# A change to a kernel

A Trainium2 kernel in Tile. Each change is traced through the code before it is run; then its result is given, and at the end why.

## The inputs

From the reference program:

~~~python
D_MODEL = 1024
BATCH = 1
SEQ = 256
DEPTH = 2
N_MIXERS = 2
N_MLA_LAYERS = (DEPTH + 1) // 2
N_DIFF_LAYERS = DEPTH // 2
MLA_NOPE = 128
MLA_ROPE = 64
MLA_V = 128
MLA_HEADS = D_MODEL // MLA_V
MLA_Q_LORA = 384
MLA_KV_LORA = 256
MLA_ROPE_THETA = 10000.0
DIFF_HEAD_DIM = 64
DIFF_HEADS = D_MODEL // (2 * DIFF_HEAD_DIM)
DIFF_ROT_DIM = DIFF_HEAD_DIM // 4
ROPE_THETA = 500000.0
D_FF = 4 * D_MODEL
Q_BLOCK = 128
DEEPNORM_ALPHA = (2 * DEPTH) ** 0.25
DEEPNORM_BETA = (8 * DEPTH) ** -0.25
LN_EPS = 1e-5
RMS_EPS = 1e-6
N_MEM = 256
D_MIX = D_MODEL
XA_HEADS = 4
XA_HEAD_DIM = D_MODEL // 16
D_XA = XA_HEADS * XA_HEAD_DIM
D_TOK = D_MIX - D_XA
CONV_WIDTH = 3
ML_HEADS = 4
ML_HEAD_DIM = D_TOK // ML_HEADS
ML_CHUNK = 64
QK_CONV_WIDTH = 4
D_FF_2 = 256 * int(math.ceil(8 * D_MODEL / 3 / 256))
DEEPNORM_ALPHA_2 = (2.0 * DEPTH) ** 0.25
DEEPNORM_BETA_2 = (8.0 * DEPTH) ** -0.25
N_CONV_LAYERS = (DEPTH + 1) // 2
N_MLSTM_LAYERS = DEPTH // 2
D_IN_CONV = 3 * D_TOK + D_XA
def setup_inputs(seed=0):
    out = dict(first_inputs(seed))
    for name, value in second_inputs(seed + 1).items():
        if name != "x":
            out[name + "_2"] = value
    return out
def setup_inputs(seed=0):
    import zlib
    import numpy as np
    out = dict(_drawn_inputs(seed))
    spreads = {}
    factors = {'mla_q_norm': 8.0,
     'mla_kv_norm': 8.0,
     'diff_lambda_q1': 2.986,
     'diff_lambda_q2': 8.0,
     'diff_subln': 8.0,
     'head_norm_g_2': 8.0}
    for name, (base, spread) in spreads.items():
        noise = np.random.default_rng([zlib.crc32(name.encode()), seed]).standard_normal(out[name].shape)
        drawn = base * np.exp(spread * noise) if base else spread * noise
        out[name] = __import__('jax').numpy.asarray(drawn.astype(out[name].dtype))
    for name, factor in factors.items():
        out[name] = (out[name] * factor).astype(out[name].dtype)
    return out
~~~

## The kernel

This version passes the check below. Parts that the changes do not touch are left out, as marked.

~~~python
import math
from contextlib import ExitStack
import concourse.bass as bass
import concourse.tile as tile
from concourse import mybir
from concourse._compat import with_exitstack
F32 = mybir.dt.float32
F32R = mybir.dt.float32r
BF = mybir.dt.bfloat16
I32 = mybir.dt.int32
AF = mybir.ActivationFunctionType
OP = mybir.AluOpType
AXX = mybir.AxisListType.X
S, D = 256, 1024
ALPHA = 4.0 ** 0.25
LN_EPS, RMS_EPS = 1e-5, 1e-6
LAMBDA_INIT = 0.8 - 0.6 * math.exp(-0.3)
NEG = -1e30
TWO_PI = 2.0 * math.pi
# ... lines 20 to 27 stand in the diff
def two_blocks(ctx, tc, widths, wts, x_tok, pos, cst_in, rows_in, ln_in, out):
    nc = tc.nc
    V, A, G, PE, SP = nc.vector, nc.scalar, nc.gpsimd, nc.tensor, nc.sync
    cst_p = ctx.enter_context(tc.tile_pool(name="cst", bufs=1))
    b8_p = ctx.enter_context(tc.tile_pool(name="b8", bufs=N_B8))
    b4_p = ctx.enter_context(tc.tile_pool(name="b4", bufs=N_B4))
    s2_p = ctx.enter_context(tc.tile_pool(name="s2", bufs=N_S2))
    sm_p = ctx.enter_context(tc.tile_pool(name="sm", bufs=4))
    ps_p = ctx.enter_context(tc.tile_pool(name="ps", bufs=8, space=bass.MemoryType.PSUM))
    ctx.enter_context(tc.manual_schedule())
    def b8(dt=F32):
        return b8_p.tile([128, 2048], dt, name="b8", tag="b8")
    def t4(dt=F32):
        return b4_p.tile([128, 1024], dt, name="b4", tag="b4")
    def s2(dt=F32):
        return s2_p.tile([128, 520], dt, name="s2", tag="s2")
    def bank():
# ... lines 45 to 51 stand in the diff
            self.h, self.lo, self.uses = h, lo, uses
        def view(self, k):
            self.h, self.lo = kn(self.h, k), kn(self.lo, k)
            return self
        def used(self):
            self.uses -= 1
            if self.uses == 0:
                st["live"] -= 1
    def load():
        while st["load"] < len(widths) and len(loaded) < N_RAW:
            n, own = widths[st["load"]]
            r = b8()
            SP.dma_start(r[:, :n], bass.AP(tensor=wts.tensor, offset=wts.offset + st["off"], ap=[[n, 128], [1, n]]))
            loaded.append((r, n, own))
            st["load"] += 1
            st["off"] += 128 * n
    def cut(r, n, h, lo):
        A.activation(h, r[:, :n], AF.Copy)
        V.tensor_tensor(lo, r[:, :n], h, op=OP.subtract)
    def split_next():
        if not loaded or not loaded[0][2] or st["live"] >= st["limit"]:
            return False
        r, n, _ = loaded.pop(0)
        h, lo = b8(F32R)[:, :n], b8(F32R)[:, :n]
        cut(r, n, h, lo)
        st["live"] += 1
# ... lines 78 to 86 stand in the diff
        while not ready:
            load()
            assert split_next(), ("no room", st)
        load()
        w = ready.pop(0)
        assert w.h.shape[1] == n, (w.h.shape, n, st)
        w.uses = uses
        st["next"] += 1
        return w
    def nxt_into(n, h, lo):
        load()
        assert not ready and not loaded[0][2]
        r, m, _ = loaded.pop(0)
        assert m == n
        cut(r, n, h, lo)
        st["next"] += 1
        load()
    due = []
    def defer(n, fn):
        due.append([n, fn])
        return due[-1]
# ... lines 108 to 121 left out
    def flush():
        while due:
            for d in due:
                d[0] -= 1
            for d in [d for d in due if d[0] <= 0]:
                due.remove(d)
                d[1]()
    def kn(t, k):
        return t.rearrange("p (k n) -> p k n", k=k)
# ... lines 131 to 139 left out
    ident = cst[:, C_ID:C_ID + 128]
# ... lines 141 to 147 left out
    X = [t4(), t4()]
# ... lines 149 to 151 left out
        SP.dma_start(rows, bass.AP(tensor=rows_in.tensor, offset=rows_in.offset, ap=[[0, 128], [1, R_HN]]))
    def split(h, lo, src):
        A.activation(h, src, AF.Copy)
        V.tensor_tensor(lo, src, h, op=OP.subtract)
    def mm_ws(o, wh, wl, xh, xl, nk, c0, first=True):
# ... lines 157 to 165 left out
    def rsqrt(y, v, scale, eps, n):
        ve, v2, t = sm(n), sm(n), sm(n)
        V.tensor_scalar(ve, v, scale, eps, op0=OP.mult, op1=OP.add)
        V.tensor_scalar(y.bitcast(I32), ve.bitcast(I32), -0.5, float(0x5F3759DF), op0=OP.mult, op1=OP.add)
        V.tensor_scalar(v2, ve, -0.5, None, op0=OP.mult)
        for _ in range(3):
            if n == 1:
                V.scalar_tensor_tensor(t, y, v2, y, op0=OP.mult, op1=OP.mult)
            else:
                V.tensor_tensor(t, y, y, op=OP.mult)
                V.tensor_tensor(t, t, v2, op=OP.mult)
            V.scalar_tensor_tensor(y, t, 1.5, y, op0=OP.add, op1=OP.mult)
    ln_i = [0]
    def ln_params():
        i = ln_i[0]
        ln_i[0] += 1
        g = b8()
# ... lines 183 to 197 stand in the diff
            V.scalar_tensor_tensor(r[:, c], r[:, c], rs, b[:, c], op0=OP.mult, op1=OP.add)
        return r
    def to_k(y, n, t, xh, xl):
        for c in range(0, n, 4):
            m = min(4, n - c)
            pt = bank().rearrange("p (k n) -> p k n", k=4)[:, :m]
            for k in range(m):
                PE.transpose(pt[:, k], y[:, (c + k) * 128:(c + k + 1) * 128], ident)
            split(xh[:, c:c + m, t * 128:(t + 1) * 128], xl[:, c:c + m, t * 128:(t + 1) * 128], pt)
    class Proj:
# ... lines 208 to 211 left out
        def unit(self, t, w, k0):
# ... lines 213 to 215 left out
                k = k0 + j
                self.seen[t] += 1
                mm_xs([(self.acc[t][n], j * 1024 + n * 512, 512) for n in range(2)], self.ah(k, t), self.al(k, t),
                      w.h, w.lo, self.seen[t] == 1, self.seen[t] == self.nk)
# ... lines 220 to 229 stand in the diff
            if t and late:
                force(late)
            y = layer_norm(X[t], pr.acc[t], res, eps, g, b)
            Y.append(y)
# ... lines 234 to 242 stand in the diff
            if k not in got:
                got[k] = nxt(2048)
            return got[k]
        return [((lambda k=k: get(k)), k) for k in ks]
    def unit_xs(o, c0, n, xh, xl, w, t, k0, k1, nk):
        tb = slice(t * 128, (t + 1) * 128)
        for k in range(k0, k1):
            mm_xs([(o, c0, n)], xh[:, k, tb], xl[:, k, tb], w.h[:, k - k0], w.lo[:, k - k0], k == 0, k == nk - 1)
        w.used()
        tick()
    def unit_ws(o, w, xh, xl, nk, c0):
        mm_ws(o, w.h, w.lo, xh, xl, nk, c0)
        w.used()
        tick()
    def ffn(X, xh, xl, late, npairs, glu, last=False):
        st["limit"] = 6
        def act(hf, a, u):
            if glu:
                sg = s2()[:, :512]
# ... lines 262 to 270 left out
        def head():
            tiles = []
            m = 2 if glu else 4
            for t in range(2):
                if t:
                    force(late)
                for q in range(2):
# ... lines 278 to 287 left out
                    def turn(hf=hf, q=q, t=t, tb=slice(t * 128, (t + 1) * 128)):
                        p2 = kn(bank(), 4)[:, :m]
                        for c in range(m):
                            PE.transpose(p2[:, c], hf[:, c * 128:(c + 1) * 128], ident)
                        for c in range(m // 2):
                            p = m // 2 * q + c
                            if t == 0:
                                H[p] = halves()
                            split(H[p][:, 0, :, tb], H[p][:, 1, :, tb], p2[:, 2 * c:2 * c + 2])
                    defer(2, turn)
        def up(p):
# ... lines 299 to 305 left out
            hf = kn(s2()[:, :512], 2)
            act(hf, pts[0], pts[-1])
            H[p] = halves()
            split(H[p][:, 0], H[p][:, 1], hf)
        pr = None
        head()
        for p in range(2 if glu else 4, npairs):
            up(p)
            if p == 4:
                flush()
            if p >= 4:
                pr = pr or Proj(lambda k, t: H[k // 2][:, 0, k % 2, t * 128:(t + 1) * 128],
                                lambda k, t: H[k // 2][:, 1, k % 2, t * 128:(t + 1) * 128], 2 * npairs)
                w = nxt(2048)
                for t in range(2):
                    pr.unit(t, w, 2 * (p - 4))
        res, eps = (2 * ALPHA, 4 * LN_EPS) if glu else (ALPHA, LN_EPS)
        units = tail_units([2 * p for p in range(npairs - 4, npairs)])
        return finish(pr, units, units, X, res, eps, last)
# ... lines 325 to 333 stand in the diff
        for j in range(2):
            unit_ws(pt[:, j], w, mh, ml, 8, j * 128)
        A.activation(kT, pt, AF.Copy)
        w = nxt(2048).view(8)
        pt = kn(bank(), 2)
        for mb in range(2):
            unit_xs(pt[:, mb], 0, 256, mh, ml, w, mb, 0, 8, 8)
        A.activation(v, pt, AF.Copy)
        MEM.append((kT, v))
    ang = cst_p.tile([128, 2, 40], F32, name="ang")
    cs = cst_p.tile([128, 2, 2, 40], F32, name="cs")
    def reduce_angle(dst, src, turn, period):
# ... lines 346 to 349 left out
        n = s2()[:, :80].rearrange("p (a b) -> p a b", a=2)
        V.tensor_scalar(n, src, 1.0 / period, turn, op0=OP.mult, op1=OP.add)
        V.tensor_scalar(n, n, 12582912.0, None, op0=OP.add)
        V.tensor_scalar(n, n, 12582912.0, None, op0=OP.subtract)
# ... lines 354 to 356 left out
    def rope_tables():
        posf = sm(2)
        V.tensor_copy(posf, posi)
        for t in range(2):
            V.tensor_scalar(ang[:, t], cst[:, C_INVF:C_INVF + 40], posf[:, t:t + 1], None, op0=OP.mult)
        reduce_angle(ang, ang, 0.0, 1024 * TWO_PI)
        for q in range(2):
            an = s2()[:, :80].rearrange("p (a b) -> p a b", a=2)
            reduce_angle(an, ang, 0.25 if q == 0 else 0.0, TWO_PI)
            if q == 0:
                V.tensor_scalar(an, an, math.pi / 2, None, op0=OP.add)
            V.tensor_scalar(an, an, 3.1415925, -3.1415925, op0=OP.min, op1=OP.max)
            A.activation(cs[:, q], an, AF.Sin)
    def rope(dst, src, t, c0, n, heads):
        cos = cs[:, 0, t, None, c0:c0 + n].to_broadcast([128, heads, n])
        sin = cs[:, 1, t, None, c0:c0 + n].to_broadcast([128, heads, n])
        a = s2()[:, :heads * 2 * n].rearrange("p (h q n) -> p h q n", h=heads, q=2)
        b = s2()[:, :heads * 2 * n].rearrange("p (h q n) -> p h q n", h=heads, q=2)
        V.tensor_tensor(a[:, :, 0], src[:, :, 0], cos, op=OP.mult)
        V.tensor_tensor(a[:, :, 1], src[:, :, 1], cos, op=OP.mult)
        V.tensor_tensor(b[:, :, 0], src[:, :, 1], sin, op=OP.mult)
        V.tensor_tensor(b[:, :, 1], src[:, :, 0], sin, op=OP.mult)
        V.tensor_tensor(dst[:, :, 0], a[:, :, 0], b[:, :, 0], op=OP.subtract)
        V.tensor_tensor(dst[:, :, 1], a[:, :, 1], b[:, :, 1], op=OP.add)
    def softmax_parts(banks, scale, sizes):
        n = len(banks)
        mx, ss = sm(n), sm(n)
        for i, s in enumerate(banks):
            V.reduce_max(mx[:, i:i + 1], s, axis=AXX)
        V.tensor_scalar(mx, mx, -scale, None, op0=OP.mult)
        for i, (s, p) in enumerate(zip(banks, sizes)):
            A.activation(p, s, AF.Exp, bias=mx[:, i:i + 1], scale=scale, accum_out=ss[:, i:i + 1])
        V.reciprocal(ss, ss)
        return ss
    def mla(X):
        xh, xl = x0h, x0l
        pq, pk = [bank() for _ in range(2)], [bank() for _ in range(2)]
        def dq_unit(t, w, k):
            tb = slice(t * 128, (t + 1) * 128)
            mm_xs([(pq[t][:, :384], 0, 384), (pk[t][:, :320], 384, 320)], xh[:, k, tb], xl[:, k, tb],
                  w[0], w[1], k == 0, k == 7)
        for k in range(2):
            w = nxt(704)
            for t in range(2):
                dq_unit(t, (w.h, w.lo), k)
                w.used()
# ... lines 403 to 429 stand in the diff
        qpe = kn(qpe[:, :1024], 4)
        def turn_c():
            for c in range(5):
                pt = bank()[:, :256]
                for t in range(2):
                    PE.transpose(pt[:, t * 128:(t + 1) * 128], c_t[t][:, c * 128:(c + 1) * 128], ident)
# ... lines 436 to 448 stand in the diff
            qr = t4()[:, :512]
            def turn_q(qr=qr, t=t):
                p2 = kn(bank(), 4)
                for c in range(4):
                    PE.transpose(p2[:, c], qr[:, c * 128:(c + 1) * 128], ident)
                A.activation(qpe[:, :, t * 128:(t + 1) * 128], p2, AF.Copy)
            unit_xs(pt, 0, 512, ch, cl, w, t, 0, 3, 3)
            rope(qr.rearrange("p (h q n) -> p h q n", h=8, q=2), pt.rearrange("p (h q n) -> p h q n", h=8, q=2),
                 t, 0, 32, 8)
            defer(4, turn_q)
        qn, kk, v = kn(b8(), 8), kn(b8(), 8), kn(b8(), 2)
        for i in range(2):
            w = nxt(1536, 4).view(3)
            for hp in range(2):
                pt = kn(bank(), 2)
                for j in range(2):
                    unit_ws(pt[:, j], w, ch, cl, 3, (2 * hp + j) * 128)
                A.activation(qn[:, 4 * i + 2 * hp:4 * i + 2 * hp + 2], pt, AF.Copy)
        w = nxt(2048, 4).view(2)
        for hp in range(4):
# ... lines 469 to 475 left out
        scale = 192.0 ** -0.5
        oh, ol = kn(b8(F32R), 8), kn(b8(F32R), 8)
        P, T, O = {}, {}, {}
        def scores(h):
            if h >= 8:
                return
            hp, j = divmod(h, 2)
# ... lines 483 to 491 left out
            ss = softmax_parts([sc[:, :128], sc[:, 128:]], scale, [p[:, :128], p[:, 128:]])
# ... lines 493 to 501 left out
        def values(h):
            hp, j = divmod(h, 2)
            if j == 0:
                O[hp] = kn(bank(), 2)
            hc = slice(h * 128, (h + 1) * 128)
# ... lines 507 to 511 left out
        w = nxt(2048).view(2)
        for t in range(2):
            tb = slice(t * 128, (t + 1) * 128)
            pt = [bank(), bank()]
            for k in range(2):
                mm_xs([(pt[n], n * 512, 512) for n in range(2)], ch[:, 3 + k, tb], cl[:, 3 + k, tb],
# ... lines 518 to 520 left out
            for n in range(2):
                A.activation(v[:, t, n * 512:(n + 1) * 512], pt[n], AF.Copy)
            scores(1 + t)
        st["limit"] = 4
        pr = Proj(lambda k, t: oh[:, k, t * 128:(t + 1) * 128], lambda k, t: ol[:, k, t * 128:(t + 1) * 128], 8)
        units = tail_units([0, 2, 4, 6])
        for h in range(8):
            turn_p(h)
            scores(h + 3)
            if h % 2 and h >= 3:
# ... lines 531 to 536 stand in the diff
        lam, pr = sm(4), s2()[:, :128]
        V.tensor_tensor(pr, rows[:, R_LAM:R_LAM + 128], rows[:, R_LAM + 128:R_LAM + 256], op=OP.mult)
        V.reduce_sum(lam[:, 0:2], pr.rearrange("p (a b) -> p a b", a=2), axis=AXX)
        A.activation(lam[:, 0:2], lam[:, 0:2], AF.Exp)
        V.tensor_tensor(lam[:, 2:3], lam[:, 1:2], lam[:, 0:1], op=OP.subtract)
        nlam = sm_p.tile([128, 1], F32, name="nlam", bufs=1)
        V.tensor_scalar(nlam, lam[:, 2:3], LAMBDA_INIT, None, op0=OP.subtract)
        subs = sm_p.tile([128, 1], F32, name="subs", bufs=1)
        V.tensor_scalar(subs, cst[:, C_SUB:C_SUB + 1], 1.0 - LAMBDA_INIT, None, op0=OP.mult)
        qT, kT, v = kn(b8(), 8), kn(b8(), 8), kn(b8(), 2)
        def done(n, t, pt):
            if n >= 4:
                A.activation(v[:, t, (n - 4) * 512:(n - 3) * 512], pt, AF.Copy)
                return
            qs = s2()[:, :512]
            A.activation(qs, pt, AF.Copy)
            hv = qs.rearrange("p (h d) -> p h d", d=64)[:, :, :16].rearrange("p h (q n) -> p h q n", q=2)
            pv = pt.rearrange("p (h d) -> p h d", d=64)[:, :, :16].rearrange("p h (q n) -> p h q n", q=2)
            rope(hv, pv, t, 32, 8, 8)
            def turn():
                p2 = kn(bank(), 4)
                for c in range(4):
                    PE.transpose(p2[:, c], qs[:, c * 128:(c + 1) * 128], ident)
                dst = (qT if n < 2 else kT)[:, 4 * (n % 2):4 * (n % 2) + 4, t * 128:(t + 1) * 128]
                A.activation(dst, p2, AF.Copy)
            defer(2, turn)
        scale = 64.0 ** -0.5
        o = [t4(), t4()]
        P, T, O = {}, {}, {}
        def scores(h):
# ... lines 567 to 577 left out
            ss = softmax_parts([q[:, a:z] for a, z in ((0, 128), (128, 384)) for q in sc], scale,
# ... lines 579 to 591 left out
        def values(h):
# ... lines 593 to 595 left out
            po, aT = O[hg], T[h]
            hc, oc = slice(h * 128, (h + 1) * 128), slice(hh * 128, (hh + 1) * 128)
# ... lines 598 to 602 left out
            for t in range(2):
                sq, ss, rs = s2()[:, :512], sm(4), sm(4)
# ... lines 605 to 617 left out
        tiles = []
# ... lines 619 to 628 left out
        for n in range(2, 6):
            if n == 5:
                flush()
                scores(0)
            pts = [bank(), bank()]
            for i in range(2):
                w = nxt(2048).view(4)
                for t in range(2):
                    unit_xs(pts[t], 0, 512, xh, xl, w, t, 4 * i, 4 * i + 4, 8)
# ... lines 638 to 640 left out
        for h in range(8):
            turn_p(h)
            scores(h + 2)
            values(h)
            if h in (5, 6):
# ... lines 646 to 652 stand in the diff
        return finish(pr, units, units, X, ALPHA, LN_EPS)
    def cross(qT, mem, mix_h, mix_l, first, step):
        kT, v = mem
        scale = 64.0 ** -0.5
        O = {}
        def scores(h):
            hp, j = divmod(h, 2)
            pr = slice(64 * j, 64 * j + 64)
            sb = kn(bank(), 2)
            for t in range(2):
                PE.matmul(sb[:, t], qT[pr, hp, t * 128:(t + 1) * 128], kT[pr, hp], start=True, stop=True)
            mx, ss = sm(2), sm(2)
            V.reduce_max(mx, sb, axis=AXX)
            V.tensor_scalar(mx, mx, -scale, None, op0=OP.mult)
            p = kn(s2()[:, :512], 2)
            for t in range(2):
                A.activation(p[:, t], sb[:, t], AF.Exp, bias=mx[:, t:t + 1], scale=scale, accum_out=ss[:, t:t + 1])
            V.reciprocal(ss, ss)
# ... lines 671 to 673 left out
        def turn(h, p):
            pt = kn(bank(), 2)
            for t in range(2):
                for m in range(2):
                    PE.transpose(pt[:, m, t * 128:(t + 1) * 128], p[:, t, m * 128:(m + 1) * 128], ident)
            pT = kn(s2()[:, :512], 2)
            A.activation(pT, pt, AF.Copy)
            defer(1, lambda: values(h, pT))
        def values(h, pT):
            hp, j = divmod(h, 2)
# ... lines 684 to 692 left out
    def conv_layer(X, xh, xl, late, mem):
        st["limit"] = 5
        mix_h, mix_l = kn(b8(F32R), 8), kn(b8(F32R), 8)
        qT = s2_p.tile([128, 2, 256], F32, name="xq", bufs=1)
        def conv(i, cx, pb):
            ac = kn(s2()[:, :512], 2)
            for j in range(2):
                def cw(q):
                    c = C_CW + 3 * (2 * i + j) + q
                    return cst[:, c:c + 1]
                V.tensor_scalar(ac[:, j], cx[:, j, 2:], cw(2), None, op0=OP.mult)
                V.scalar_tensor_tensor(ac[:, j], cx[:, j, :256], cw(0), ac[:, j], op0=OP.mult, op1=OP.add)
                V.scalar_tensor_tensor(ac[:, j], cx[:, j, 1:257], cw(1), ac[:, j], op0=OP.mult, op1=OP.add)
            V.tensor_tensor(ac, ac, pb, op=OP.mult)
            split(mix_h[:, 2 * i:2 * i + 2], mix_l[:, 2 * i:2 * i + 2], ac)
# ... lines 708 to 711 left out
        tiles = []
        cx0, bT = padded(), kn(s2()[:, :512], 2)
        for t in range(2):
            if t:
                force(late)
            tb = slice(t * 128, (t + 1) * 128)
            p1, p2 = bank(), bank()
            for q in range(4):
# ... lines 720 to 723 left out
                if q == 1:
                    ct = s2()[:, :512]
# ... lines 726 to 729 left out
            def turn(ct=ct, bq=bq, t=t, tb=tb):
                pa, pb = bank(), bank()[:, :256]
                for c in range(2):
                    PE.transpose(pa[:, c * 128:(c + 1) * 128], ct[:, c * 128:(c + 1) * 128], ident)
                    PE.transpose(pa[:, 256 + c * 128:256 + (c + 1) * 128], bq[:, c * 128:(c + 1) * 128], ident)
                    PE.transpose(pb[:, c * 128:(c + 1) * 128], bq[:, 256 + c * 128:256 + (c + 1) * 128], ident)
                V.tensor_copy(cx0[:, :, 2 + t * 128:2 + (t + 1) * 128], kn(pa[:, :256], 2))
                A.activation(bT[:, :, tb], kn(pa[:, 256:], 2), AF.Copy)
                A.activation(qT[:, :, tb], kn(pb, 2), AF.Copy)
                if t:
                    conv(0, cx0, bT)
            defer(1 + t, turn)
        cross(qT, mem, mix_h, mix_l, 2, 2)
        for i in (1, 2):
            pts = []
            for _ in range(3):
                w = nxt(2048).view(8)
                pt = kn(bank(), 2)
                for j in range(2):
                    unit_ws(pt[:, j], w, xh, xl, 8, j * 128)
                pts.append(pt)
            pc, px, pb = pts
            cc, cx = kn(s2()[:, :512], 2), padded()
            A.activation(cc, pc, AF.Copy)
            V.tensor_tensor(cx[:, :, 2:], cc, px, op=OP.mult)
            conv(i, cx, pb)
# ... lines 756 to 782 stand in the diff
            V.tensor_scalar(z, e, 2.0, None, op0=OP.add)
            V.reciprocal(z, z)
            V.tensor_tensor(z, z, e, op=OP.mult)
            V.tensor_tensor(z2, z, z, op=OP.mult)
            V.tensor_scalar(e, z2, 1.0 / 17, None, op0=OP.mult)
            for q in range(15, 1, -2):
                V.scalar_tensor_tensor(e, e, 1.0 / q, z2, op0=OP.add, op1=OP.mult)
# ... lines 790 to 796 stand in the diff
            PE.matmul(pf[:, 1], tri, lf[:, 1], start=True, stop=False)
            PE.matmul(pf[:, 1], ones, lf[:, 0], start=False, stop=True)
            V.tensor_tensor(ga, li, pf, op=OP.subtract)
# ... lines 800 to 823 stand in the diff
                PE.transpose(pm[:, t], mm[:, t, h:h + 1].to_broadcast([128, 128]), ident)
            md = kn(s2()[:, :256], 2)
            V.tensor_tensor(md, pm, maskp[:, None, :].to_broadcast([128, 2, 128]), op=OP.add)
            w = W[h // 2][:, h % 2]
# ... lines 828 to 842 stand in the diff
            if t:
                gates()
# ... lines 845 to 866 stand in the diff
            ps = bank()[:, :384]
            PE.matmul(ps[:, :256], qk[:, 3 + j, :128], qk[:, j], start=True, stop=False)
            PE.matmul(ps[:, :256], qk[pr, 5, :128], qk[pr, 2], start=False, stop=True)
            PE.matmul(ps[:, 256:], qk[:, 3 + j, 128:], qk[:, j, 128:], start=True, stop=False)
            PE.matmul(ps[:, 256:], qk[pr, 5, 128:], qk[pr, 2, 128:], start=False, stop=True)
            sc = s2()[:, :384]
# ... lines 873 to 897 stand in the diff
            for i in range(3):
                w = nxt(2048).view(8)
                pt = kn(bank(), 2)
                for j in range(2):
                    unit_ws(pt[:, j], w, xh, xl, 8, j * 128)
# ... lines 903 to 939 stand in the diff
    s = diff(*s)
    s = ffn(*s, 16, False)
    s = ffn(*s, 11, True)
    s = conv_layer(*s, MEM[0])
# ... lines 944 to 946 left out
    ffn(*s, 11, True, last=True)
    assert st["next"] == len(widths)
def _pack(I):
    import numpy as np
    tiles, kinds = [], []
    def put(w, kt=None, own=True):
        k = w.shape[0] // 128
        kt = kt or k
        for k0 in range(0, k, kt):
            m = min(kt, k - k0)
            tiles.append(w[k0 * 128:(k0 + m) * 128].reshape(m, 128, -1).transpose(1, 0, 2).reshape(128, -1))
            kinds.append(own)
# ... lines 959 to 988 left out
    for n in range(6):
        put(a["diff_w_qkv"][0][:, n * 512:(n + 1) * 512], 4)
    put(a["mem_2"][0].T, own=False)
    for c in (0, 256):
        cols(a["w_kv_mem_2"][1], c)
    put(a["diff_w_o"][0], 2)
# ... lines 995 to 1002 left out
    put(a["w_out_2"][0][768:])
    put(a["w_out_2"][0][:768], 2)
    ffn2(0, 1)
    ffn2(1, 0)
    w = a["w_in_mlstm_2"][0]
# ... lines 1008 to 1013 stand in the diff
            for j in range(2):
                c = base + (2 * hp + j) * 192
                chunks.append(list(range(c, c + 128)))
# ... lines 1017 to 1023 stand in the diff
    ffn2(1, 1)
    widths = [(t.shape[1], own) for t, own in zip(tiles, kinds)]
    flat = np.empty(sum(t.size for t in tiles), np.float32)
    o = 0
    for t in tiles:
# ... lines 1029 to 1074 left out
~~~

## The check

Each version is built for the chip and then run in the instruction-level simulator with its race detector on. The run must end, and the outputs must be finite and agree with the reference within bounds. A version can fail by a data race, a semaphore race, a deadlock, NaN or inf, wrong values, a read of memory that it has not written, or a refusal by the build. The simulator fills memory that was never written with NaN and refuses most reads of bytes that still belong to an earlier tile. Tile gives a tile its slot at its first write; tiles of one tag take their slots in the order in which the code first writes them, while other ready work may be reordered; a deadlock over slots is found when the kernel is built. The race detector takes semaphore waits and drains, with what follows from them, as order. Queue order serves between TensorE's matmuls and transposes, except in the row-tile case below; on another engine it does not order a compute instruction's write after an earlier compute instruction's read, whatever the distance. It also counts as data races, when nothing orders them, two engines on one PSUM bank and 32-partition quadrant, reads included; two matmuls from different row tiles of one tiling mode into one bank and quadrant; and two Pool instructions in which different Q7 cores both read or both write the same 16 partitions, the cores being counted from each operand's start partition. A wait on an engine's compute instruction covers its earlier compute instructions. Most reads of SBUF or PSUM bytes last written under another tensor's name are refused, padding included.

## Change 1, to the kernel above

~~~diff
--- before.py
+++ after.py
@@ -20,8 +20,8 @@
 C_ID, C_MASK, C_MASKP, C_TRI, C_INVF = 0, 128, 256, 384, 512
 C_QN, C_KVN, C_SUB, C_CW, C_QKC = 552, 555, 557, 558, 576
 C_COLS = 576 + 48
-N_B8, N_B4, N_S2, N_RAW = 17, 10, 6, 2
-HOLD = (0, 0)
+N_B8, N_B4, N_S2, N_RAW = 18, 9, 5, 2
+PLAN = {6: ((1, 0, 1, 0), (0, 0, 0, 0)), 5: ((1, 0, 1, 1), (0, 0, 0, 0)), 4: ((1, 0, 1, 1), (1, 0, 0, 0))}
 R_LAM, R_BG, R_HN = 0, 256, 264
 R_COLS = 264 + 768
 @with_exitstack
@@ -45,7 +45,7 @@
         return ps_p.tile([128, 512], F32, name="bank", tag="bank")
     def sm(n=8, dt=F32):
         return sm_p.tile([128, 8], dt, name="sm", tag="sm", bufs=24)[:, :n]
-    st = {"load": 0, "off": 0, "next": 0, "live": 0, "limit": 3, "hold": 0}
+    st = {"load": 0, "off": 0, "next": 0, "live": 0, "limit": 3, "plan": []}
     loaded, ready = [], []
     class Tile:
         def __init__(self, h, lo, uses):
@@ -78,9 +78,7 @@
         ready.append(Tile(h, lo, 0))
         return True
     def pump():
-        if st["hold"] > 0:
-            st["hold"] -= 1
-        else:
+        if st["plan"].pop(0) if st["plan"] else True:
             split_next()
         load()
     def nxt(n, uses=2):
@@ -183,15 +181,14 @@
         SP.dma_start(g, bass.AP(tensor=ln_in.tensor, offset=ln_in.offset + i * 2048, ap=[[0, 128], [1, 2048]]))
         return g[:, :1024], g[:, 1024:]
     def layer_norm(xt, acc, res, eps, g, b):
-        r, su, mean, ss, rs = t4(), sm(2), sm(2), sm(1), sm(1)
+        r, su, mean, ss, rs = t4(), sm(2), sm(1), sm(1), sm(1)
         for n in range(2):
             c = slice(n * 512, n * 512 + 512)
             V.scalar_tensor_tensor(r[:, c], xt[:, c], res, acc[n], op0=OP.mult, op1=OP.add, accum_out=su[:, n:n + 1])
-        V.tensor_scalar(mean[:, 0:1], su[:, 0:1], su[:, 1:2], 1.0 / D, op0=OP.add, op1=OP.mult)
-        V.tensor_scalar(mean[:, 1:2], mean[:, 0:1], -1.0, None, op0=OP.mult)
+        V.tensor_scalar(mean, su[:, 0:1], su[:, 1:2], -1.0 / D, op0=OP.add, op1=OP.mult)
         sq = s2_p.tile([128, 1040], BF, name='sq', tag='s2')[:, :1024]
-        A.activation(sq, r, AF.Square, bias=mean[:, 1:2], accum_out=ss)
-        V.scalar_tensor_tensor(r, r, mean[:, 0:1], g, op0=OP.subtract, op1=OP.mult)
+        A.activation(sq, r, AF.Square, bias=mean, accum_out=ss)
+        V.scalar_tensor_tensor(r, r, mean, g, op0=OP.add, op1=OP.mult)
         rsqrt(rs, ss, 1.0 / D, eps, 1)
         for n in range(2):
             c = slice(n * 512, n * 512 + 512)
@@ -220,10 +217,14 @@
             w.used()
             tick()
     def finish(pr, first, second, X, res, eps, last=False):
-        Y, xh, xl, late = [], None, None, None
+        Y, late = [], None
         g, b = ln_params()
-        if not last:
-            xh, xl = kn(b8(F32R), 8), kn(b8(F32R), 8)
+        st["limit"] = 6
+        new = []
+        def turn(y, t):
+            if not new:
+                new.extend(kn(b8(F32R), 8) for _ in range(2))
+            to_k(y, 8, t, *new)
         for t, units in enumerate((first, second)):
             for w, k in units:
                 pr.unit(t, w() if callable(w) else w, k)
@@ -234,9 +235,9 @@
             if last:
                 SP.dma_start(out[t * 128:(t + 1) * 128], y)
             else:
-                late = defer(3, lambda y=y, t=t: to_k(y, 8, t, xh, xl))
-                st["hold"] = HOLD[t]
-        return Y, xh, xl, late
+                late = defer(3, lambda y=y, t=t: turn(y, t))
+                st["plan"] = list(PLAN[st["limit"]][t])
+        return Y, *(new or (None, None)), late
     def tail_units(ks):
         got = {}
         def get(k):
@@ -325,9 +326,11 @@
     def masked(o, last):
         PE.matmul(o, idb, maskb, start=False, stop=last)
     MEM = []
-    def mem_kv():
+    def mem_load():
         mh, ml = kn(b8(F32R), 8), kn(b8(F32R), 8)
         nxt_into(2048, mh.rearrange("p k n -> p (k n)"), ml.rearrange("p k n -> p (k n)"))
+        return mh, ml
+    def mem_kv(mh, ml):
         kT, v = s2_p.tile([128, 2, 256], F32, name="memk", bufs=2), s2_p.tile([128, 2, 256], F32, name="memv", bufs=2)
         w = nxt(2048).view(8)
         pt = kn(bank(), 2)
@@ -403,27 +406,30 @@
         for i in range(1, 4):
             x_piece(i)
             w = nxt(1408).view(2)
-            if i == 1:
-                rope_tables()
             for t in range(2):
                 for j in range(2):
                     dq_unit(t, (w.h[:, j], w.lo[:, j]), 2 * i + j)
                 w.used()
                 tick()
+        mh, ml = mem_load()
+        split_next()
+        split_next()
         late_loads()
-        c_t = []
+        ss, rs = sm(4), sm(4)
+        c_t = [t4(), t4()]
         for t in range(2):
-            ss, rs, ct = sm(2), sm(2), t4()
-            A.activation(ct[:, :384], pq[t][:, :384], AF.Square, accum_out=ss[:, 0:1])
-            A.activation(ct[:, 384:640], pk[t][:, :256], AF.Square, accum_out=ss[:, 1:2])
-            V.tensor_scalar(ss[:, 0:1], ss[:, 0:1], 256.0 / 384.0, None, op0=OP.mult)
-            rsqrt(rs, ss, 1.0 / 256, RMS_EPS, 2)
-            V.tensor_scalar(ct[:, :384], pq[t][:, :384], rs[:, 0:1], None, op0=OP.mult)
-            V.tensor_scalar(ct[:, 384:640], pk[t][:, :256], rs[:, 1:2], None, op0=OP.mult)
-            ke = ct[:, 640:768].rearrange("p (d q n) -> p d q n", d=2, q=2)
-            rope(ke[:, 0:1], pk[t][:, None, 256:320].rearrange("p h (q n) -> p h q n", q=2), t, 0, 32, 1)
-            V.tensor_copy(ke[:, 1:2], ke[:, 0:1])
-            c_t.append(ct)
+            A.activation(c_t[t][:, :384], pq[t][:, :384], AF.Square, accum_out=ss[:, 2 * t:2 * t + 1], scale=(256.0 / 384.0) ** 0.5)
+            A.activation(c_t[t][:, 384:640], pk[t][:, :256], AF.Square, accum_out=ss[:, 2 * t + 1:2 * t + 2])
+        rsqrt(rs, ss, 1.0 / 256, RMS_EPS, 4)
+        for t in range(2):
+            V.tensor_scalar(c_t[t][:, :384], pq[t][:, :384], rs[:, 2 * t:2 * t + 1], None, op0=OP.mult)
+            V.tensor_scalar(c_t[t][:, 384:640], pk[t][:, :256], rs[:, 2 * t + 1:2 * t + 2], None, op0=OP.mult)
+        def rope_k():
+            rope_tables()
+            for t in range(2):
+                ke = c_t[t][:, 640:768].rearrange("p (d q n) -> p d q n", d=2, q=2)
+                rope(ke[:, 0:1], pk[t][:, None, 256:320].rearrange("p h (q n) -> p h q n", q=2), t, 0, 32, 1)
+                V.tensor_copy(ke[:, 1:2], ke[:, 0:1])
         ch, cl = kn(b8(F32R), 8), kn(b8(F32R), 8)
         qpe = b8()
         kpe = qpe[:, 1024:1280]
@@ -436,13 +442,17 @@
                 gc = cst[:, C_QN + c:C_QN + c + 1]
                 A.activation(ch[:, c], pt, AF.Copy, scale=gc)
                 V.scalar_tensor_tensor(cl[:, c], pt, gc, ch[:, c], op0=OP.mult, op1=OP.subtract)
+            rope_k()
+        def turn_k():
             pt = bank()[:, :256]
             for t in range(2):
                 PE.transpose(pt[:, t * 128:(t + 1) * 128], c_t[t][:, 640:768], ident)
             V.tensor_copy(kpe, pt)
-        d = defer(3, turn_c)
-        mem_kv()
+        d = defer(2, turn_c)
+        defer(6, turn_k)
+        mem_kv(mh, ml)
         force(d)
+        st["limit"] = 4
         w = nxt(1536).view(3)
         for t in range(2):
             pt = bank()
@@ -531,6 +541,8 @@
                 w, k = units[h // 2 - 1]
                 pr.unit(0, w(), k)
             values(h)
+        pump()
+        pump()
         return finish(pr, units[3:], units, X, ALPHA, LN_EPS)
     def diff(X, xh, xl, late):
         st["limit"] = 4
@@ -646,7 +658,7 @@
                 turn_o(0, h - 5)
         defer(2, lambda: turn_o(1, 0))
         defer(3, lambda: turn_o(1, 1))
-        mem_kv()
+        mem_kv(*mem_load())
         flush()
         pr = Proj(lambda k, t: oh[:, k, t * 128:(t + 1) * 128], lambda k, t: ol[:, k, t * 128:(t + 1) * 128], 8)
         units = tail_units([0, 2, 4, 6])
@@ -756,27 +768,25 @@
         flush()
         return mix_out(X, mix_h, mix_l)
     def mix_out(X, mix_h, mix_l):
-        st["limit"] = 4
         pr = Proj(lambda k, t: mix_h[:, k, t * 128:(t + 1) * 128], lambda k, t: mix_l[:, k, t * 128:(t + 1) * 128], 8)
         units = tail_units([6, 0, 2, 4])
         return finish(pr, units, units, X, ALPHA, LN_EPS)
     def mlstm_layer(X, xh, xl, late, mem):
-        st["limit"] = 4
+        st["limit"] = 6
         v = kn(b8()[:, :1544], 2)
         vh = v.rearrange("p t (h d) -> p t h d", h=4)
         G.memset(vh[:, :, :, 192:193], 1.0)
-        def small(n):
-            return s2_p.tile([128, 2, n], F32, name=f"g{st['next']}_{len(names)}", tag=f"g{len(names)}", bufs=1)
-        names = []
-        def col():
-            names.append(0)
-            return small(4)
-        gt = s2_p.tile([128, 2, 8], F32, name="gt", bufs=1)
+        def small(n, name):
+            return s2_p.tile([128, 2, n], F32, name=name, tag=name, bufs=1)
+        gt = small(8, "gt")
         li, fx = gt[:, :, :4], gt[:, :, 4:8]
-        e, z, z2, lf, ga, fs, mm, en = (col() for _ in range(8))
+        e, z, z2, lf, ga, fs, mm, en = (small(4, f"g{i}") for i in range(8))
         mask, maskp = cst[:, C_MASK:C_MASK + 128], cst[:, C_MASKP:C_MASKP + 128]
         tri = cst[:, C_TRI:C_TRI + 128]
         W = [t4().rearrange("p (h n) -> p h n", h=2)[:, :, :384] for _ in range(2)]
+        qT = s2_p.tile([128, 2, 256], F32, name="xq", bufs=1)
+        hn = t4()[:, :768]
+        SP.dma_start(hn, bass.AP(tensor=rows_in.tensor, offset=rows_in.offset + R_HN, ap=[[0, 128], [1, 768]]))
         def gates():
             V.scalar_tensor_tensor(e, fx, -1.0, fx, op0=OP.mult, op1=OP.min)
             A.activation(e, e, AF.Exp)
@@ -790,7 +800,7 @@
             V.scalar_tensor_tensor(e, e, 1.0, z, op0=OP.add, op1=OP.mult)
             V.tensor_scalar(z, fx, 0.0, None, op0=OP.min)
             V.scalar_tensor_tensor(lf, e, -2.0, z, op0=OP.mult, op1=OP.add)
-            defer(2, sums)
+            defer(3, sums)
         def sums():
             pf = bank()[:, :8].rearrange("p (t h) -> p t h", t=2)
             PE.matmul(pf[:, 0], tri, lf[:, 0], start=True, stop=True)
@@ -800,24 +810,22 @@
             V.tensor_copy(fs, pf)
             defer(1, maxima)
         def maxima():
-            for hp in range(2):
-                pa = bank().rearrange("p (h t n) -> p h t n", h=2, t=2)
-                for j in range(2):
-                    for t in range(2):
-                        h = 2 * hp + j
-                        PE.transpose(pa[:, j, t], ga[:, t, h:h + 1].to_broadcast([128, 128]), ident)
-                tmp = s2()[:, :512].rearrange("p (t h n) -> p t h n", t=2, h=2)
-                for t in range(2):
-                    V.tensor_tensor(tmp[:, t], pa[:, :, t], mask[:, None, :].to_broadcast([128, 2, 128]), op=OP.add)
-                    V.reduce_max(mm[:, t, 2 * hp:2 * hp + 2], tmp[:, t], axis=AXX)
-                m0 = sm(2)
-                V.reduce_max(m0, pa[:, :, 0], axis=AXX)
-                V.tensor_tensor(mm[:, 1, 2 * hp:2 * hp + 2], mm[:, 1, 2 * hp:2 * hp + 2], m0, op=OP.max)
-            V.tensor_scalar(mm, mm, 0.0, None, op0=OP.max)
+            pa = bank()[:4, :256]
+            for t in range(2):
+                PE.transpose(pa[:, t * 128:(t + 1) * 128], ga[:, t], ident)
+            gT = s2()[:4, :512]
+            V.tensor_copy(gT[:, :256], pa)
+            V.tensor_tensor_scan(gT[:, 256:], gT[:, :256], gT[:, :256], 0.0, op0=OP.max, op1=OP.max)
+            defer(1, lambda: maxima_t(gT))
+        def maxima_t(gT):
+            pm = bank()[:, :8].rearrange("p (t h) -> p t h", t=2)
+            for t in range(2):
+                PE.transpose(pm[:, t], gT[:, 256 + t * 128:256 + (t + 1) * 128], ident[:4, :4])
+            V.tensor_copy(mm, pm)
             V.tensor_tensor(en, fs, mm, op=OP.add)
             A.activation(en, en, AF.Exp, scale=-1.0)
             for h in range(4):
-                defer(3 + h, lambda h=h: decay(h))
+                defer(1 + h, lambda h=h: decay(h))
         def decay(h):
             pm = kn(bank()[:, :256], 2)
             for t in range(2):
@@ -828,15 +836,15 @@
             A.activation(w[:, :128], md[:, 0], AF.Exp, bias=ga[:, 0, h:h + 1], scale=-1.0)
             A.activation(w[:, 128:256], pm[:, 1], AF.Exp, bias=ga[:, 0, h:h + 1], scale=-1.0)
             A.activation(w[:, 256:], md[:, 1], AF.Exp, bias=ga[:, 1, h:h + 1], scale=-1.0)
-        gv, va = [], []
+        tiles = []
         for t in range(2):
             if t:
                 force(late)
             p = bank()[:, :264]
             for i in range(2):
                 if t == 0:
-                    gv.append(nxt(4 * 264).view(4))
-                unit_xs(p, 0, 264, xh, xl, gv[i], t, 4 * i, 4 * i + 4, 8)
+                    tiles.append(nxt(4 * 264).view(4))
+                unit_xs(p, 0, 264, xh, xl, tiles[i], t, 4 * i, 4 * i + 4, 8)
             V.tensor_tensor(gt[:, t], p[:, 256:264], rows[:, R_BG:R_BG + 8], op=OP.add)
             A.activation(vh[:, t, 2, 128:192], p[:, :64], AF.Copy)
             A.activation(vh[:, t, 3, :192], p[:, 64:256], AF.Copy)
@@ -845,22 +853,28 @@
             p = bank()
             for i in range(2):
                 if t == 0:
-                    va.append(nxt(2048).view(4))
-                unit_xs(p, 0, 512, xh, xl, va[i], t, 4 * i, 4 * i + 4, 8)
+                    tiles.append(nxt(2048).view(4))
+                unit_xs(p, 0, 512, xh, xl, tiles[2 + i], t, 4 * i, 4 * i + 4, 8)
             A.activation(vh[:, t, 0:2, :192], p[:, :384].rearrange("p (h d) -> p h d", h=2), AF.Copy)
             A.activation(vh[:, t, 2, :128], p[:, 384:], AF.Copy)
-        st["limit"] = 3
+            if t == 0:
+                tiles.append(nxt(2048).view(8))
+            p = bank()[:, :256]
+            unit_xs(p, 0, 256, xh, xl, tiles[4], t, 0, 8, 8)
+            qs = s2()[:, :256]
+            A.activation(qs, p, AF.Copy)
+            def turn_q(qs=qs, t=t):
+                p2 = kn(bank()[:, :256], 2)
+                for c in range(2):
+                    PE.transpose(p2[:, c], qs[:, c * 128:(c + 1) * 128], ident)
+                A.activation(qT[:, :, t * 128:(t + 1) * 128], p2, AF.Copy)
+            defer(1, turn_q)
+        st["limit"] = 4
         mix_h, mix_l = kn(b8(F32R), 8), kn(b8(F32R), 8)
-        qT = s2_p.tile([128, 2, 256], F32, name="xq", bufs=1)
-        w = nxt(2048).view(8)
-        pt = kn(bank(), 2)
-        for j in range(2):
-            unit_ws(pt[:, j], w, xh, xl, 8, j * 128)
-        A.activation(qT, pt, AF.Copy)
-        cross(qT, mem, mix_h, mix_l, 1, 2)
+        cross(qT, mem, mix_h, mix_l, 2, 1)
         hs = [t4()[:, :768], t4()[:, :768]]
         scale = 192.0 ** -0.5
-        QK = []
+        QK, DEN, MV, PN = [], [], [], {}
         def head_s(h):
             hp, j = divmod(h, 2)
             qk, pr = QK[hp], slice(64 * j, 64 * j + 64)
@@ -873,25 +887,59 @@
             V.scalar_tensor_tensor(sc, ps, scale, W[hp][:, j], op0=OP.mult, op1=OP.mult)
             defer(1, lambda: head_v(h, sc))
         def head_v(h, sc):
-            pn = kn(bank(), 2)[:, :, :193]
+            hp, j = divmod(h, 2)
+            pn = PN[h] = kn(bank(), 2)[:, :, :193]
             PE.matmul(pn[:, 0], sc[:, :128], vh[:, 0, h], start=True, stop=True)
             PE.matmul(pn[:, 1], sc[:, 128:256], vh[:, 0, h], start=True, stop=False)
             PE.matmul(pn[:, 1], sc[:, 256:], vh[:, 1, h], start=False, stop=True)
-            den, mv, rs = sm(2), sm(4), sm(2)
+            if j == 0:
+                DEN.append(sm(4))
+                MV.append(sm(8))
+            den, mv = DEN[hp][:, 2 * j:2 * j + 2], MV[hp][:, 4 * j:4 * j + 4]
+            bs = sm_p.tile([128, 2, 6], F32, name="bs")
             V.tensor_copy(den, pn[:, :, 192])
+            for t in range(2):
+                V.bn_stats(bs[:, t], pn[:, t, :192])
             V.scalar_tensor_tensor(den, den, -1.0, den, op0=OP.mult, op1=OP.max)
+            V.bn_aggr(mv[:, 0:2], bs[:, 0:1])
             V.tensor_tensor(den, den, en[:, :, h], op=OP.max)
+            V.bn_aggr(mv[:, 2:4], bs[:, 1:2])
+            if j:
+                defer(0, lambda: normalize(hp))
+        def normalize(hp):
+            den = DEN[hp]
+            mv = MV[hp].rearrange("p (c q) -> p c q", q=2)
+            var, rs, nb = sm(4), sm(4), sm(4)
             V.reciprocal(den, den)
-            bs = sm_p.tile([128, 2, 6], F32, name="bs")
-            for t in range(2):
-                hc = hs[t][:, h * 192:(h + 1) * 192]
-                V.tensor_scalar(hc, pn[:, t, :192], den[:, t:t + 1], None, op0=OP.mult)
-                V.bn_stats(bs[:, t], hc)
-                V.bn_aggr(mv[:, 2 * t:2 * t + 2], bs[:, t:t + 1])
-            rsqrt(rs, mv.rearrange("p (t q) -> p t q", t=2)[:, :, 1], 1.0, LN_EPS, 2)
-            for t in range(2):
-                hc = hs[t][:, h * 192:(h + 1) * 192]
-                V.tensor_scalar(hc, hc, mv[:, 2 * t:2 * t + 1], rs[:, t:t + 1], op0=OP.subtract, op1=OP.mult)
+            V.tensor_tensor(var, mv[:, :, 1], den, op=OP.mult)
+            V.tensor_tensor(var, var, den, op=OP.mult)
+            rsqrt(rs, var, 1.0, LN_EPS, 4)
+            V.scalar_tensor_tensor(rs, rs, 0.5, den, op0=OP.mult, op1=OP.mult)
+            V.scalar_tensor_tensor(nb, mv[:, :, 0], -1.0, rs, op0=OP.mult, op1=OP.mult)
+            for t in range(2):
+                for j in range(2):
+                    h, c = 2 * hp + j, 2 * j + t
+                    A.activation(hs[t][:, h * 192:(h + 1) * 192], PN[h][:, t, :192], AF.Identity,
+                                 bias=nb[:, c:c + 1], scale=rs[:, c:c + 1])
+                V.tensor_tensor(hs[t][:, hp * 384:(hp + 1) * 384], hs[t][:, hp * 384:(hp + 1) * 384],
+                                og[:, t, hp * 384:(hp + 1) * 384], op=OP.mult)
+        def turn_h(hp, t):
+            pt = kn(bank(), 4)[:, :3]
+            for c in range(3):
+                PE.transpose(pt[:, c], hs[t][:, (3 * hp + c) * 128:(3 * hp + c + 1) * 128], ident)
+            tb = slice(t * 128, (t + 1) * 128)
+            split(mix_h[:, 3 * hp:3 * hp + 3, tb], mix_l[:, 3 * hp:3 * hp + 3, tb], pt)
+        og = kn(b8()[:, :1536], 2)
+        def gate(t, p, c0, n):
+            A.activation(og[:, t, c0:c0 + n], p, AF.Tanh, scale=0.5)
+            V.scalar_tensor_tensor(og[:, t, c0:c0 + n], og[:, t, c0:c0 + n], 1.0, hn[:, c0:c0 + n], op0=OP.add, op1=OP.mult)
+        po = [bank(), bank()]
+        for i in range(2):
+            w = nxt(2048).view(4)
+            for t in range(2):
+                unit_xs(po[t], 0, 512, xh, xl, w, t, 4 * i, 4 * i + 4, 8)
+        for t in range(2):
+            gate(t, po[t], 0, 512)
         for hp in range(2):
             qk = b8()[:, :1536].rearrange("p (c n) -> p c n", c=6)
             QK.append(qk)
@@ -903,37 +951,31 @@
                 u, ac = kn(s2()[:, :518], 2), kn(s2()[:, :512], 2)
                 G.memset(u[:, :, :3], 0.0)
                 A.activation(u[:, :, 3:], pt, AF.Copy)
-                for j in range(2):
-                    def cw(q):
+                def conv(u=u, ac=ac, pt=pt, i=i, hp=hp, qk=qk):
+                    def cw(j, q):
                         c = C_QKC + 4 * (6 * hp + 2 * i + j) + q
                         return cst[:, c:c + 1]
-                    V.tensor_scalar(ac[:, j], u[:, j, 3:], cw(3), None, op0=OP.mult)
+                    for j in range(2):
+                        A.activation(ac[:, j], pt[:, j], AF.Copy, scale=cw(j, 3))
                     for q in range(3):
-                        V.scalar_tensor_tensor(ac[:, j], u[:, j, q:q + 256], cw(q), ac[:, j], op0=OP.mult, op1=OP.add)
-                A.activation(qk[:, 2 * i:2 * i + 2], ac, AF.Silu)
-            defer(3, lambda hp=hp: head_s(2 * hp))
-            defer(4, lambda hp=hp: head_s(2 * hp + 1))
-        hn = t4()[:, :768]
-        SP.dma_start(hn, bass.AP(tensor=rows_in.tensor, offset=rows_in.offset + R_HN, ap=[[0, 128], [1, 768]]))
-        og = kn(b8()[:, :1536], 2)
-        po = [bank(), bank()]
-        for i in range(2):
-            w = nxt(2048).view(4)
-            for t in range(2):
-                unit_xs(po[t], 0, 512, xh, xl, w, t, 4 * i, 4 * i + 4, 8)
-        for t in range(2):
-            A.activation(og[:, t, :512], po[t], AF.Sigmoid)
+                        for j in range(2):
+                            V.scalar_tensor_tensor(ac[:, j], u[:, j, q:q + 256], cw(j, q), ac[:, j], op0=OP.mult, op1=OP.add)
+                    A.activation(qk[:, 2 * i:2 * i + 2], ac, AF.Silu)
+                conv()
+            if hp == 0:
+                defer(2, lambda: head_s(0))
+                defer(3, lambda: head_s(1))
+                defer(6, lambda: turn_h(0, 0))
+                defer(6, lambda: turn_h(0, 1))
         w = nxt(2048).view(8)
         p3 = kn(bank(), 2)
+        defer(1, lambda: head_s(2))
+        defer(1, lambda: head_s(3))
         for t in range(2):
+            defer(1, lambda t=t: gate(t, p3[:, t], 512, 256))
             unit_xs(p3[:, t], 0, 256, xh, xl, w, t, 0, 8, 8)
-        flush()
-        for t in range(2):
-            A.activation(og[:, t, 512:], p3[:, t], AF.Sigmoid)
-            V.tensor_tensor(og[:, t], og[:, t], hn, op=OP.mult)
-        for t in range(2):
-            V.tensor_tensor(hs[t], hs[t], og[:, t], op=OP.mult)
-            to_k(hs[t], 6, t, mix_h, mix_l)
+        defer(2, lambda: turn_h(1, 0))
+        defer(2, lambda: turn_h(1, 1))
         return mix_out(X, mix_h, mix_l)
     s = mla(X)
     s = ffn(*s, 16, False)
@@ -1008,6 +1050,7 @@
     put(np.concatenate([w[:, 1536 + 512:2304], w[:, 3072:3080]], 1), 4)
     put(w[:, 1536:2048], 4)
     cols(w, 3080)
+    put(w[:, 2304:2816], 4)
     chunks = []
     for hp in range(2):
         for base in (0, 768):
@@ -1017,7 +1060,6 @@
             chunks.append([base + (2 * hp + j) * 192 + 128 + d for j in range(2) for d in range(64)])
     for i in range(6):
         put(w[:, chunks[2 * i] + chunks[2 * i + 1]])
-    put(w[:, 2304:2816], 4)
     put(w[:, 2816:3072])
     put(a["w_out_2"][1][768:])
     put(a["w_out_2"][1][:768], 2)
~~~

### Trace

1. Hunks in order:
   - Pool counts: b8 17→18, b4 10→9, s2 6→5. `HOLD` becomes `PLAN`, and `pump` follows it.
   - `layer_norm` keeps only the negated mean.
   - `finish` sets limit 6 and allocates xh/xl inside `turn`.
   - `mem_kv` is split into `mem_load` and `mem_kv`.
   - `mla`: four-column rsqrt, `rope_k`/`turn_k` deferred, and two extra pumps before `finish`.
   - `mix_out` drops its limit.
   - `mlstm_layer`: scan for maxima, `qT` through a transpose, the first 512 columns of the output gate moved before q/k, statistics taken on the unnormalised PSUM result, `normalize`, `turn_h`.
   - `_pack`: the 2304:2816 columns move ahead of the q/k chunks.

2. Space. b8 147456, b4 36864 and s2 10400 bytes make 194720, against 139264+40960+12480=192704 before: growth of 2016 bytes. Visible others: `xq` 2048, memk/memv 8192, cst 2496, rows 1056, cs 640, ang 320, sm 768, small tiles under 1 KiB. That is near 211000 of about 208 KiB. Some constants (`idb`, `maskb`, `ones`) have their allocation left out, so the total cannot be closed; about 1 to 2 KiB remains by this count.

3. `layer_norm`: `mean = (su0+su1)*(-1/D)`. Square takes `bias=mean`, giving r−μ. `op0=OP.add` with the negated mean gives (r−μ)·g. Same values as before.

4. `finish` returns `*(new or (None, None))`. Is `new` filled at the return? At t=1 `if t and late: force(late)` precedes the second `layer_norm`, so `turn` for t=0 has run. With `last`, `late` stays None and None is returned, unused.

5. b8 slots in `finish` after conv: mix 2, parameters 1, raw 2. At the end of t=0, live is at most 6. In t=1 the plan is 1,0,1,0: unit 0 frees one (5) and pumps to 6; unit 1 goes to 5; unit 2 to 4, pumped to 5, and `turn` fires. 10+2+2+1+2=17 of 18. In `mla`, four tail tiles plus one pumped tile give fewer. `PLAN[st["limit"]]` is indexed with 6, since `finish` sets it. Closed.

6. `mla`: `mem_load` comes after the last 1408 tile and before anything else is taken; `not ready and not loaded[0][2]` holds because split_next refuses a tile with own false. The two split_next calls take the two w_kv tiles under limit 3. ss: `scale=(256/384)**0.5` is squared, then 1/256 gives 1/384. Later, at limit 4: ch, cl, qpe, qn, kk, v, oh, ol =8, split 8, raw 2: at most 18.

7. Does `rope` of q read `cs` before it is written? `turn_c` (delay 2) calls `rope_k`, hence `rope_tables`, and `force(d)` precedes the q units. `turn_k` (delay 6) fires on the second q unit, after four mem ticks; `c_t[:, 640:768]` was written by `rope_k` and `kpe` is filled before `scores`. Banks: pq, pk hold four; pq is freed by the normalisation, so the mem bank and the five in `turn_c` have room.

8. Weight order in `mlstm_layer`: two 264 tiles, two 512-column tiles, the `cols(w, 3080)` tile, two gate tiles, six q/k, one 256 tile, then w_out. `_pack` now emits the same. At t=0 five tiles stay live under limit 6, so nxt has room; each is used twice.

9. `maxima`: `ga[:, t]` [128,4] transposes into `pa` [4,128]; the scan gives max(max(a, state), a) from 0.0, a running max over 256 columns, equal to the old masked maximum, cross-block maximum and floor at 0. The way back uses [4,128] with `ident[:4,:4]` into `pm[:, t]` [128,4]. Only the four written partitions are read. Row tile 0 both times.

10. Ticks from `gates`: two va units and one qT unit, so `sums` at tick 3, `maxima` 4, `maxima_t` 5, `decay(h)` 6 to 9. `turn_q` for t=1 runs at tick 4. cross starts with first=2; its deferral lines are left out, but an entry of 2 falls at tick 5, after `qT` is whole. `head_s(0)` comes at tick 15, after W.

11. s2 with five slots there: first writes run p0, p1, md0, p2, pT0, md1, p3, md2, pT1, md3, pT2. At most five are wanted, and each older reader comes earlier in the code. In the q/k loop sc0, u, ac, sc1: sc0 is read by `head_v` right after sc1. Closed as far as printed; some of the diff layer's s2 and b4 lines are left out.

12. PSUM banks: po holds two through ticks 4 to 7 beside sb, pt and pm, under eight. PN0, PN1 run from ticks 3–4 of the second q/k pass to `normalize(0)` on tick 4; `turn_h(0,·)` follows on tick 6.

13. Does `normalize(1)` read og before it is written? `head_v(2)`, `head_v(3)`, `gate(1)` run on the second p3 tick; `normalize(1)`, appended by `head_v(3)`, runs behind `gate(1)`. `turn_h(1,·)` runs on the second unit's tick. Unit 6 reads cross's chunks and unit 0 reads 0–1, both already written; unit 2, reading chunk 3, comes after. Order holds.

14. Values: rs=rsqrt(var·den²+eps), then ×0.5×den; nb=−mean·rs; Identity gives 0.5·(pn−mean)·den·rsqrt. Gate (tanh(x/2)+1)·hn supplies the other factor 2 of the sigmoid. mv index 4j+2t matches c=2j+t. bn_stats reads PSUM on VectorE, and ScalarE reads it for Identity; the Trainium skill allows both.

15. b8 in `mlstm_layer`: xh, xl, v, mix 2, og, qk 2 = 8, live 4 gives 8, raw 2: exactly 18. By the mix write the second po tile has been used, so live is at most 4. In `finish`: mix 2, g 1, 12, 2 = 17.

16. Forecast: no fault follows from the printed lines. The riskiest new access is unit 2's read of `mix_h` chunk 3, closed by `defer(2, lambda: turn_h(1, 0))`, on the tick just ahead of it. The remaining risk is a slot deadlock or lack of space in the exactly filled pools, where some lines are left out.

Verdict before the run: it passes the check (chance of passing: 77 in 100).

### Result

The version passed the check.

## Why change 1 passed

A near version read memory that it had not written, or went out of bounds:

~~~text
RuntimeError: Attempt to read data for sbuf tensor b8_11938 (id: 1257) accessed memory that's potentially conflicting with
  - b8_11873 (line 39, id: 1245)
~~~

From that version to this one:

~~~diff
--- before.py
+++ after.py
@@ -906,5 +906,5 @@
             V.bn_aggr(mv[:, 2:4], bs[:, 1:2])
             if j:
-                normalize(hp)
+                defer(0, lambda: normalize(hp))
         def normalize(hp):
             den = DEN[hp]
@@ -973,7 +973,6 @@
         defer(1, lambda: head_s(3))
         for t in range(2):
+            defer(1, lambda t=t: gate(t, p3[:, t], 512, 256))
             unit_xs(p3[:, t], 0, 256, xh, xl, w, t, 0, 8, 8)
-        for t in range(2):
-            gate(t, p3[:, t], 512, 256)
         defer(2, lambda: turn_h(1, 0))
         defer(2, lambda: turn_h(1, 1))
~~~

The tightest place is the head-pair-1 read of `og`. `normalize(1)` reads `og[:, t, 384:768]`, of which columns 512 to 767 come only from `gate(t, p3[:, t], 512, 256)`.

Here `head_s(2)` and `head_s(3)` run on the first p3 tick, with the gate for t=0. On the second tick `head_v(2)` and `head_v(3)` run, then the gate for t=1, which was deferred earlier. `defer(0, lambda: normalize(hp))` is appended behind it, so it runs after every column is written. The body of `tick` is left out; list order as in `flush` gives this.

The near version called `normalize(hp)` inside `head_v(3)`, on the second p3 tick, while both gates stood after the loop. The multiply therefore read `og` columns 512 to 767 before any write under that name. The message fits: a read of one b8 tile (`b8_11938`, likely `og`) meets bytes of an earlier b8 tile, `b8_11873`. It does not name the instruction.

The rule, from the stated check and this message: for most reads, bytes must be written under the tile's own name before they are read. The kernel before change 1 multiplied by `og` only after `flush()` and both Sigmoid writes.

The trace in hindsight. The forecast was right. Step 13 decided it: it asked whether `normalize(1)` reads `og` before it is written, and placed `gate(1)` on the second p3 tick and `normalize(1)` behind it. That is exactly where the near version failed. Step 16 ranked the `mix_h` chunk 3 read as riskiest; the near run points to `og` instead. Steps 5, 7, 10, 11 and 13 rest partly on the left-out body of `tick`, steps 10, 11 and 15 on left-out lines of `cross`, and step 2 on unseen allocations. The pass settles the doubts on total space and on a slot deadlock in the exactly filled pools, as far as the build and simulator go. A chip run is not run.

To carry over. When a change moves a consumer into a deferred callback, list by tick and by queue order each write of the columns it reads. Here a producer placed after the loop came later than a callback that fired inside the loop.
